# Modulated transformer block with Fourier mixing, attention, expert-choice MoE, final norm

A Trainium2 kernel in raw Bass, and a series of changes to it. Each change is traced through the code, then its result is given.

The kernel runs in three phases, each built from blocks with one instruction stream per engine, ordered by hand-placed semaphores. Phase a computes modulation, normalisation and projections; phase b computes Fourier mixing, attention and routing, and leaves token rows in `h2_d` and `acc_d`. Phase m picks 128 tokens for each of 16 experts, gathers them from `h2_d`, and runs every expert in four steps whose fp32 weights are loaded into `raw` and split into high and low parts by the scalar and vector engines. Gpsimd scatter-adds each expert's gated rows `ysc` into `acc_d`, one scatter waiting for the one before through `y_out`. At the end the sync engine reloads `acc_d` into `xa`, which reuses the bytes of `raw`; the scalar engine sums squares, gpsimd forms `rstd`, the vector engine scales by `fgain`, and the rows are stored to `out_d`.

## The inputs

The reference program's inputs, by name, type and shape:

~~~text
x: float32 [1, 1024, 1024]
c: float32 [1, 1024]
ctx: float32 [1, 256, 1024]
c_ctx: float32 [1024]
w_mod: float32 [1, 1024, 6144]
b_mod: float32 [1, 6144]
norm_mix_g: float32 [1, 1024]
norm_ffn_g: float32 [1, 1024]
w_in: float32 [1, 1024, 1536]
w_four: float32 [1, 4, 64, 64]
q_norm_g: float32 [1, 64]
k_norm_g: float32 [1, 64]
w_out: float32 [1, 1024, 1024]
w_router: float32 [1, 1024, 16]
w_gate: float32 [1, 16, 1024, 2048]
w_up: float32 [1, 16, 1024, 2048]
w_down: float32 [1, 16, 2048, 1024]
final_norm_g: float32 [1024]
~~~

## The kernel

This version passes the check below. Parts that the changes do not touch are left out, as marked.

~~~python
from contextlib import ExitStack
import numpy as np
import concourse.bass as bass
from concourse import mybir
P = 128
D = 1024
N = 1024
L = 256
HD = 64
NQ, NKV = 12, 4
REP = NQ // NKV
FG, FD = 4, 64
FW = FG * FD
QW, KW = NQ * HD, NKV * HD
IN = FW + QW + 2 * KW
QK = QW + KW
NH = NQ + NKV
E = 16
DE = 2048
CAP = 2 * N // E
GRID = 64
EPS = 1e-6
ROOT = float(D) ** 0.5
KD = D // P
TL, TC = N // P, L // P
TS = TL + TC
KEYS = N + L
HALF = N // 2
UC = 512
UM = 256
SCALE = HD ** -0.5 * HD
# ... lines 32 to 34 left out
ALU = mybir.AluOpType
ACT = mybir.ActivationFunctionType
AX = mybir.AxisListType.X
INPUTS = ["x", "c", "ctx", "c_ctx", "b_mod", "norm_mix_g", "norm_ffn_g", "w_four",
# ... lines 39 to 60 left out
def column_units(w, n):
    return w.reshape(KD, P, w.shape[1] // n, n).transpose(2, 1, 0, 3).reshape(w.shape[1] // n, P, KD * n)
# ... lines 63 to 66 left out
    return np.stack([g, u, d], axis=2)
def build(nc, a, out):
    ctx = ExitStack()
    def dram(name, shape, dt):
        return nc.dram_tensor(name, shape, dt, kind="Internal").ap()
    def sem(name):
        return ctx.enter_context(nc.semaphore(name))
    def sb(name, shape, dt=F32, where=ctx):
        return where.enter_context(nc.sbuf_tensor(name, shape, dt))
    x_d = a["x"].rearrange("b (t p) d -> (b t) p d", p=P)
    ctx_d = a["ctx"].rearrange("b (t p) d -> (b t) p d", p=P)
    out_d = out.rearrange("b (t p) d -> (b t) p d", p=P)
    w_mod, w_in = a["w_mod"], a["w_in"]
    def row(v):
        return v.partition_broadcast(P)
    q_d = dram("q_scratch", [TL, NQ, HD, 2 * P], F32)
    mod_d = dram("mod_scratch", [4 * D], F32)
    h2_d = dram("h2_scratch", [N, D], F32)
    acc_d = dram("acc_scratch", [N, D], F32)
    with ctx:
        psum = ctx.enter_context(nc.psum_tensor("banks", [P, 8, 512], F32))
        ident = sb("ident", [P, P])
        ones = sb("ones", [P, P])
        G1, SH2, SC2, G2 = range(4)
        eps_c = sb("eps_c", [P, 2])
        K = ExitStack()
        ks = sb("ks", [P, NKV, KEYS], F32R, K)
        vs = sb("vs", [P, TS, NKV, 2, HD], F32R, K)
        f_tok = sb("f_tok", [P, TL, FW], F32, K)
        unit_in = nc_phase_a(nc, sem, a, psum, ident, ones, eps_c, ks, vs, f_tok, q_d, mod_d, x_d, ctx_d, w_mod, w_in)
        y_t = sb("y_t", [P, 2, N], F32, K)
        rows = ctx.enter_context(nc.sbuf_tensor("rows", [P, 4, D], F32, side="right"))
        aff = ctx.enter_context(nc.sbuf_tensor("aff", [E, N], F32, side="right"))
        nc_phase_b(nc, ctx, sem, sb, a, K, psum, ident, ones, rows, aff, eps_c, ks, vs, f_tok, y_t,
                   q_d, mod_d, h2_d, acc_d, x_d)
        K.close()
        nc_phase_m(nc, ctx, sem, sb, a, psum, ident, rows, aff, eps_c, h2_d, acc_d, out_d, unit_in)
def after(eng, sem_, v):
    if not (isinstance(v, int) and v <= 0):
        eng.wait_ge(sem_, v)
def nc_phase_a(nc, sem, a, psum, ident, ones, eps_c, ks, vs, f_tok, q_d, mod_d, x_d, ctx_d, w_mod, w_in):
    KB = 1024
    base = (nc.sbuf_base + 63) // 64 * 64
    def at(name, shape, dt, off):
        return nc.alloc_sbuf_tensor_at(name, shape, dt, offset=base + off)
    NCH = IN // UC
    CW = KD * UC
    HALF_UNIT = KD * UM // 2
    RING = 3
# ... lines 116 to 152 left out
    NC_UNITS, NR_UNITS = 2 * D // UM, 4 * D // UM
    XT, PJ, QT, MB = 0, 2, 5, 7
    def lat(n):
        return n >= TC
    def qt_count(n):
        return min(n, TC) + 2 * max(n - TC, 0)
    def w_parts(c):
        return 2 * (2, 1, 0).index(c)
    ON_DVE = (2, 5, 7)
    ON_PE = tuple(u for u in range(NC_UNITS) if u not in ON_DVE)
    with nc.Block() as block:
        @block.sync
        def _(sp):
            for r, v in ((0, a["c"].rearrange("b (k p) -> (b k) p", p=P)), (KD, a["c_ctx"].rearrange("(k p) -> k p", p=P)),
                         (2 * KD, a["b_mod"][0][0:2 * D].rearrange("(k p) -> k p", p=P)),
                         (4 * KD, a["norm_mix_g"][0].rearrange("(k p) -> k p", p=P))):
                sp.dma_start(vec[r:r + v.shape[0], :], v).then_inc(s["small_in"], 16)
            for u in range(NC_UNITS):
                sp.dma_start(slot[u][:, :, :].rearrange("p k n -> p (k n)"), w_mod[u]).then_inc(unit_in[u], 16)
            for c in (2, 1, 0):
                sp.dma_start(w_raw[:, c, :, :].rearrange("p k n -> p (k n)"), w_in[c]).then_inc(w_raw_in[c], 16)
                if c == 2:
                    sp.dma_start(g_qk[:, 0, :], a["q_norm_g"][0].partition_broadcast(P)).then_inc(s["kv_tab"], 16)
                    sp.dma_start(g_qk[:, 1, :], a["k_norm_g"][0].partition_broadcast(P)).then_inc(s["kv_tab"], 16)
            sp.dma_start(rope[:, :, :, :].rearrange("p a t d -> p (a t d)"), a["rope"]).then_inc(s["rope_in"], 16)
            def load(i):
                if i < RING:
                    sp.wait_ge(s["unit_used"], len(ON_PE))
                    sp.wait_ge(s["first_used"], len(ON_DVE))
                else:
                    sp.wait_ge(s["mod_used"], i - RING + 1)
                u, half = 2 * (i // 4) + i % 2, i // 2 % 2
                sp.dma_start(ring[i % RING][:, :], w_mod[NC_UNITS + u][:, half * HALF_UNIT:(half + 1) * HALF_UNIT]).then_inc(ring_in[i % RING], 16)
            def row_store(n):
                sp.wait_ge(s["row_ev"], n + 1)
                sp.dma_start(mod_d[n * 2 * UM:(n + 1) * 2 * UM].unsqueeze(0), mrow[:, :]).then_inc(s["row_out"], 16)
            def store(n):
                sp.wait_ge(s["qlo_done"], qt_count(n + 1))
                for par in range(2):
                    rows_ = slice(par * HD, (par + 1) * HD)
                    if lat(n):
                        sp.dma_start(q_d[n - TC].rearrange("(j b) d n -> b d j n", b=2)[par],
                                     qst[rows_, 0:6, :, :].rearrange("p j a n -> p j (a n)").bitcast(F32)).then_inc(s["q_out"], 16)
                    for h in range(2):
                        sp.dma_start(ks[h * HD:(h + 1) * HD, par:NKV:2, n * P:(n + 1) * P].bitcast(F32), qst[rows_, 6:8, h, :].bitcast(F32)).then_inc(s["k_out"], 16)
            for n in range(TS + 2):
                for i in range(3) if TC <= n < TS else ():
                    load(4 * (n - TC) + i)
                if TC < n <= TS:
                    row_store(n - 1 - TC)
                if n >= 2:
                    store(n - 2)
                if TC <= n < TS:
                    load(4 * (n - TC) + 3)
            sp.wait_ge(s["row_out"], 16 * TL)
            sp.wait_ge(s["q_out"], 32 * TL)
            sp.wait_ge(s["k_out"], 64 * TS)
        @block.gpsimd
        def _(pool):
            pool.memset(ident[:, :], 0.0).then_inc(s["pool_order"], 1)
            pool.memset(ones[:, :], 1.0)
            pool.memset(eps_c[:, 0:1], -0.5)
            pool.memset(eps_c[:, 1:2], EPS * D)
            pool.wait_ge(s["pool_order"], 1)
            pool.affine_select(out=ident[:, :], in_=ident[:, :], compare_op=ALU.not_equal, fill=1.0,
                               base=0, pattern=[[-1, P]], channel_multiplier=1).then_inc(s["ident_done"], 1)
            pool.memset(ss[:, 2, :], -0.5)
            pool.memset(ss[:, 3, :], EPS * HD).then_inc(s["eps_done"], 1)
            pool.wait_ge(s["eps_done"], 1)
            def rstd(n):
                st = stat[:, n % 2, :]
                pool.wait_ge(s["ss_done"], n + 1)
                pool.tensor_tensor(st[:, 1:2], st[:, 0:1], eps_c[:, 1:2], ALU.add).then_inc(s["mean_done"], 1)
                pool.wait_ge(s["mean_done"], n + 1)
                pool.tensor_tensor(st[:, 2:3], st[:, 1:2], eps_c[:, 0:1], ALU.pow).then_inc(s["rstd_done"], 1)
            def squares(n):
                c0 = 0 if lat(n) else QW
                pool.wait_ge(s["ev2"], n + 1)
                after(pool, s["rope_done"], n)
                pool.tensor_tensor(sq[:, c0:QK], prj[:, c0:QK], prj[:, c0:QK], ALU.mult).then_inc(s["sq_done"], 1)
            def rstd16(n):
                h0 = 0 if lat(n) else NQ
                pool.wait_ge(s["ss16_done"], n + 1)
                pool.tensor_tensor(ss[:, 1, h0:NH], ss[:, 0, h0:NH], ss[:, 3, h0:NH], ALU.add).then_inc(s["eps_done"], 1)
                pool.wait_ge(s["eps_done"], n + 2)
                pool.tensor_tensor(ss[:, 0, h0:NH], ss[:, 1, h0:NH], ss[:, 2, h0:NH], ALU.pow).then_inc(s["rstd16_done"], 1)
            rstd(0)
            rstd(1)
            for n in range(TS + 1):
                if 1 < n + 1 < TS:
                    rstd(n + 1)
                if n >= 1:
                    squares(n - 1)
                    rstd16(n - 1)
        @block.scalar
        def _(act):
            def load_x(n):
                after(act, s["xT_done"], 2 * n)
                act.dma_start(xt[:, :], ctx_d[n] if n < TC else x_d[n - TC]).then_inc(s["x_in"], 16)
            def square(n):
                act.wait_ge(s["x_in"], 16 * (n + 1))
                after(act, s["xn_done"], n - 1)
                after(act, s["hf_done"], 2 * n if n != 1 else 0)
                act.activation(psum[:, XT:XT + 2, :].rearrange("p a n -> p (a n)"), xt[:, :], ACT.Square, accum_out=stat[:, n % 2, 0:1]).then_inc(s["ss_done"], 1)
            def normal(n):
                act.wait_ge(s["rstd_done"], n + 1)
                act.activation(xt[:, :], xt[:, :], ACT.Identity, scale=stat[:, n % 2, 2:3]).then_inc(s["xn_done"], 1)
            def turn(n, half):
                j = 0 if lat(n) else 1
                act.wait_ge(s["xT_done"], 2 * n + half + 1)
                if half == 0:
                    after(act, s["pj2"], n - 1)
                    if n == 0:
                        act.wait_ge(s["cols_done"], 2)
                for k in range(4 * half, 4 * half + 4):
                    i = act.activation(h_f[n % 2][:, k, :], psum[:, XT + half, k % 4 * P:(k % 4 + 1) * P], ACT.Identity,
                                       scale=mod_col[:, 0, j, k:k + 1], bias=mod_col[:, 1, j, k:k + 1])
                i.then_inc(s["hf_done"], 1)
# ... lines 271 to 303 left out
            def row(n):
                act.wait_ge(s["row_mm"], n + 1)
                after(act, s["row_out"], 16 * n)
                act.activation(mrow[:, :], psum[0:1, MB, :], ACT.Copy).then_inc(s["row_ev"], 1)
# ... lines 308 to 497 left out
            def turn(n, half):
                pe.wait_ge(s["xn_done"], n + 1)
                after(pe, s["hf_done"], 2 * (n - 1) + half + 1 if n > 0 else 0)
                for k in range(4 * half, 4 * half + 4):
                    i = pe.transpose(psum[:, XT + half, k % 4 * P:(k % 4 + 1) * P], xt[:, k * P:(k + 1) * P], ident[:, :])
                i.then_inc(s["xT_done"], 1)
# ... lines 504 to 527 left out
            def row(n):
                pe.wait_ge(s["mod_used"], 4 * n + 4)
                if n > 0:
                    pe.wait_ge(s["row_ev"], n)
                else:
                    pe.wait_ge(s["cols_done"], 2)
                pe.matmul(psum[0:1, MB, :], ones[:, 0:1], acc[:, :, :].rearrange("p a n -> p (a n)"), start=True, stop=True).then_inc(s["row_mm"], 1)
# ... lines 535 to 573 left out
def nc_phase_b(nc, ctx, sem, sb, a, K, psum, ident, ones, rows, aff, eps_c, ks, vs, f_tok, y_t,
               q_d, mod_d, h2_d, acc_d, x_d):
    G1, SH2, SC2, G2 = range(4)
    F = ExitStack()
    TH, HB = TL // 2, HALF // 2
# ... lines 579 to 589 left out
        def _(sp):
            for i in range(2):
                for h in range(2):
                    sp.dma_start(dft[:, i, 2 * h:2 * h + 2, :], a["dft"][i, h]).then_inc(dft_in[2 * i + h], 16)
        @block.vector
        def _(dve):
            for b, op in ((0, ALU.add), (1, ALU.subtract)):
                dve.tensor_tensor(pm[:, b, :, :], f_tok[:, 0:TH, :], f_tok[:, TH:TL, :], op).then_inc(s["pm_done"], 1)
            dve.memset(gt[:, :, 1, 0:1], 0.0)
            dve.memset(wf[:, :, :], 0.0).then_inc(s["wf_zero"], 1)
            for c in range(2):
                dve.wait_ge(s["ab_mm"], c + 1)
                dve.tensor_copy(ab[:, c, :, :].rearrange("p a n -> p (a n)"), psum[:, 4 + c, 0:3 * P]).then_inc(s["ab_done"], 1)
            for c in range(2):
                dve.wait_ge(s["y_mm"], 3 * c + 2)
                dve.tensor_copy(y_t[:, c, N - 2:HALF:-2], psum[:, 6 + c, 1:HB])
                dve.tensor_copy(y_t[:, c, N - 1:HALF:-2], psum[:, 6 + c, HB:HALF]).then_inc(s["y_done"], 1)
                dve.wait_ge(s["y_mm"], 3 * c + 3)
                dve.tensor_copy(y_t[:, c, HALF:HALF + 1], psum[:, 4 + c, 384:385]).then_inc(s["y_done"], 1)
        @block.scalar
        def _(act):
            act.dma_start(chan[:, :, :], a["chan"].rearrange("a p n -> p a n")).then_inc(s["chan_in"], 16)
            act.wait_ge(s["wf_zero"], 1)
            for g in range(FG):
                h = g % 2
                act.dma_start(wf[h * FD:(h + 1) * FD, g // 2, h * FD:(h + 1) * FD], a["w_four"][0, g]).then_inc(s["chan_in"], 16)
            for i in range(2):
                for c in range(2):
                    act.wait_ge(s["g_mm"], 2 * i + c + 1)
                    act.activation(gt[:, c, i, i:HALF], psum[:, 2 * c + i, i:HALF], ACT.Copy).then_inc(s["g_done"], 1)
                    if i == 1:
                        act.activation(mid[:, c:c + 1], psum[:, 2 * c + 1, 0:1], ACT.Copy).then_inc(s["mid_done"], 1)
            for c in range(2):
                act.wait_ge(s["y_mm"], 3 * c + 1)
                act.activation(y_t[:, c, 0:HALF].rearrange("p (j b) -> p b j", b=2),
                               psum[:, 2 * c, :].rearrange("p (b j) -> p b j", b=2), ACT.Copy).then_inc(s["y_done"], 1)
        @block.tensor
        def _(pe):
            for i in range(2):
                for c in range(2):
                    for b in range(2):
                        if i == 0:
                            pe.wait_ge(s["pm_done"], b + 1)
                        for t in range(TH):
                            if c == 0 and b == 0 and t % 2 == 0:
                                pe.wait_ge(dft_in[2 * i + t // 2], 16)
                            m = pe.matmul(psum[:, 2 * c + i, b * HB:(b + 1) * HB], pm[:, b, t, c * P:(c + 1) * P],
                                          dft[:, i, t, b * HB:(b + 1) * HB], start=(t == 0), stop=(t == TH - 1))
                    m.then_inc(s["g_mm"], 1)
                if i == 0:
                    pe.wait_ge(s["chan_in"], 16 * 5)
                    for c in range(2):
                        for j in range(3):
                            m = pe.matmul(psum[:, 4 + c, j * P:(j + 1) * P], chan[:, j, :], wf[:, c, :], start=True, stop=True)
                        m.then_inc(s["ab_mm"], 1)
            pe.wait_ge(s["ab_done"], 2)
            for c in range(2):
                pe.wait_ge(s["g_done"], 3 + c)
                pe.matmul(psum[:, 2 * c, :], ab[:, c, 0, :], gt[:, c, 0, :], start=True, stop=False)
                pe.matmul(psum[:, 2 * c, :], ab[:, c, 1, :], gt[:, c, 1, :], start=False, stop=True).then_inc(s["y_mm"], 1)
                pe.matmul(psum[:, 6 + c, 1:HALF], ab[:, c, 0, :], gt[:, c, 0, 1:HALF], start=True, stop=False)
                pe.matmul(psum[:, 6 + c, 1:HALF], ab[:, c, 2, :], gt[:, c, 1, 1:HALF], start=False, stop=True).then_inc(s["y_mm"], 1)
                pe.wait_ge(s["mid_done"], c + 1)
                pe.matmul(psum[:, 4 + c, 384:385], ab[:, c, 0, :], mid[:, c:c + 1], start=True, stop=True).then_inc(s["y_mm"], 1)
    F.close()
    B = ExitStack()
# ... lines 656 to 683 left out
    CH = [(0, 512), (512, 1024), (1024, KEYS)]
    NCH = len(CH)
    NS = NCH * NQ
    KT = TS
    NT = KT * NKV
    PTB, OB, MB = 4, 6, 7
# ... lines 690 to 692 left out
    def schedule(eng_step, eng):
        eng_step(0, False, True)
        eng_step(1, True, True)
        with eng.Fori(2, TL) as t:
            eng_step(t, True, True)
        eng_step(TL, True, False)
# ... lines 699 to 723 left out
    with nc.Block() as block:
# ... lines 725 to 762 left out
        def _(pool):
            def step(t, prev, cur):
# ... lines 765 to 769 left out
                for i in range(NQ):
                    if i in fl:
                        G = 4 * t + fl[i]
# ... lines 773 to 805 left out
        def _(act):
            def step(t, prev, cur):
                use = use_numbers(prev, cur)
                fl = flushes(prev, cur)
                for i in range(NQ):
                    its = items(i, prev, cur)
                    ex = behind(t, i, prev, cur)
                    for c in range(NCH + 1):
# ... lines 814 to 823 left out
                        if c == 0 and i in fl:
                            G = 4 * t + fl[i]
# ... lines 826 to 862 left out
        def _(dve):
            def step(t, prev, cur):
# ... lines 865 to 873 left out
                for i in range(NQ):
                    its = items(i, prev, cur)
                    for c in range(NCH + 1):
# ... lines 877 to 884 left out
                        if c < len(its):
                            k = its[c]
                            dve.wait_ge(s["hi_done"], NT * t + k + 1)
                            dve.tensor_tensor(ptl[:, k % 4, :], psum[:, PTB + k % 2, 0:REP * P], pth[:, k % 4, :].bitcast(F32),
                                              ALU.subtract).then_inc(s["lo_done"], 1)
                        if c == 0 and i in fl:
                            G = 4 * t + fl[i]
# ... lines 892 to 894 left out
                            after(dve, s["mix_done"], G)
                            dve.tensor_tensor(osum[h, :], psum[h, OB, 0:REP * P], oth[h, :], ALU.add).then_inc(s["osum_done"], 1)
                    if i % REP == 0 and behind(t, i, prev, cur):
                        tb, h = behind(t, i, prev, cur)
# ... lines 899 to 907 left out
                    if prev and i in (4, 5):
# ... lines 909 to 911 left out
                        if j == 0:
                            if isinstance(t, int) and t == 1:
                                dve.wait_ge(s["rows_done"], 1)
                            dve.wait_ge(s["x_in"], 16 * t)
                            after(dve, s["x2_out"], 16 * (t - 1))
                            after(dve, s["h2a"], t - 1)
                        dve.tensor_tensor(x2[:, c], psum[:, MB, :], rows[:, G1, c], ALU.mult).then_inc(s["misc_free"], 1)
                        dve.wait_ge(s["misc_free"], misc(t, use[f"OP{j}"]) + 1)
                        dve.tensor_tensor(x2[:, c], x2[:, c], xr[:, c], ALU.add).then_inc(s["x2_done"], 1)
                    if prev and i == 7:
                        dve.wait_ge(s["rstd_done"], t)
                        after(dve, s["h2_out"], 16 * (t - 1))
                        dve.scalar_tensor_tensor(out=h2[:, :], in0=x2[:, :], scalar=st2[:, 2:3], in1=rows[:, SC2, :],
                                                 op0=ALU.mult, op1=ALU.mult).then_inc(s["h2a"], 1)
                    if prev and i == 10:
                        dve.wait_ge(s["misc_mm"], misc(t, use["RT"]) + 1)
                        chain(dve.tensor_reduce(lg[:, 2, 1:2], psum[:, MB, 0:E], AX, ALU.max))
                        dve.tensor_scalar(st2[:, 3:4], lg[:, 2, 1:2], -1.0, None, ALU.mult).then_inc(s["neg_done"], 1)
                    if prev and i == 11:
                        dve.wait_ge(s["lexp"], t)
                        chain(dve.reciprocal(lg[:, 2, 2:3], lg[:, 2, 0:1]))
                        dve.tensor_scalar(lg[:, 0, :], lg[:, 1, :], lg[:, 2, 2:3], None, ALU.mult).then_inc(s["misc_free"], 1)
            schedule(step, dve)
        @block.tensor
        def _(pe):
            def step(t, prev, cur):
                use = use_numbers(prev, cur)
                fl = flushes(prev, cur)
                def times(k):
                    n = NT * t + k
                    g, kt = k // KT, k % KT
                    pe.wait_ge(s["lo_done"], n + 1)
                    if kt == 0:
                        after(pe, s["osum_done"], 4 * t + g)
# ... lines 946 to 951 left out
                for i in range(NQ):
                    its = items(i, prev, cur)
                    for c in range(NCH + 1):
# ... lines 955 to 968 left out
                        if c < len(its):
# ... lines 970 to 974 left out
                            if not (isinstance(t, int) and t == 0 and k < 2):
                                pe.wait_ge(s["lo_done"], n - 1)
                            for r in range(REP):
                                ins = pe.transpose(psum[:, PTB + k % 2, r * P:(r + 1) * P],
# ... lines 979 to 982 left out
                        if c == 0 and i in fl:
                            G = 4 * t + fl[i]
# ... lines 985 to 1004 left out
                            ins = pe.transpose(psum[:, MB, k * P:(k + 1) * P], h2[:, (4 * j + k) * P:(4 * j + k + 1) * P], ident[:, :])
                        ins.then_inc(s["misc_mm"], 1)
                    if prev and i == 10:
                        misc_free("RT")
                        for k in range(KD):
                            ins = pe.matmul(psum[:, MB, 0:E], h2t[:, k, :], wrt[:, k, :], start=(k == 0), stop=(k == KD - 1))
                        ins.then_inc(s["misc_mm"], 1)
                    if prev and i == 11:
                        misc_free("AF")
                        pe.transpose(psum[0:E, MB, 0:P], lg[:, 0, :], ident[:, :]).then_inc(s["misc_mm"], 1)
            schedule(step, pe)
    B.close()
def nc_phase_m(nc, ctx, sem, sb, a, psum, ident, rows, aff, eps_c, h2_d, acc_d, out_d, unit_in):
    G1, SH2, SC2, G2 = range(4)
    M = ExitStack()
    CH = KD * UC // 2
    NJ = DE // UC
    NK = UC // P
    w_exp = a["w_exp"]
    raw = [[sb(f"raw{w}{c}", [P, CH], F32, M) for c in range(2)] for w in range(3)]
    H2 = 32
    EH = H2 + E
    NH2 = N // 2
    cand = sb("cand", [EH, NH2], F32, M)
    top = sb("top", [EH, CAP], F32, M)
# ... lines 1030 to 1034 left out
    gcol = sb("gcol", [P, E], F32, M)
    idx_g = sb("idx_g", [P, 1], U32, M)
    idx_s = sb("idx_s", [P, 1], U32, M)
    gate_s = sb("gate_s", [P, 1], F32, M)
    xe = sb("xe", [P, D], F32, M)
    x_hi, x_lo = ([sb(f"x_{n}{i}", [P, KD, P], F32R, M) for i in range(2)] for n in ("hi", "lo"))
    w_hi, w_lo = ([[sb(f"w_{n}{i}{c}", [P, CH], F32R, M) for c in range(2)] for i in range(2)] for n in ("hi", "lo"))
    sil = sb("sil", [P, UC], F32, M)
    hid = sb("hid", [P, UC], F32, M)
    h_hi, h_lo = (sb(f"h_{n}", [P, NK, P], F32R, M) for n in ("hi", "lo"))
    d_hi, d_lo = ([sb(f"d_{n}{k}", [P, D], F32R, M) for k in range(NK)] for n in ("hi", "lo"))
    ysc = sb("ysc", [P, D], F32, M)
    carry = sb("carry", [P, 2], F32, M)
    fgain = sb("fgain", [P, D], F32, M)
    xa = [raw[t // 4][t // 2 % 2][:, t % 2 * D:(t % 2 + 1) * D] for t in range(TL)]
    sqj = raw[2][0][:, 0:D]
    fst = sb("fst", [P, TL, 3], F32, M)
    s = {n: sem("m_" + n) for n in (
        "top_order", "cand_zero", "cand_done", "merged", "carried", "top_done", "top_t", "cols_done", "idx_g", "x_in", "x_mm", "x_a", "x_b",
        "gate_mm", "up_mm", "sil_done", "hid_done", "ht_mm", "ht_done", "down_mm", "y_done", "y_out", "sel_done",
        "hi_done", "lo_done", "d_hi_done", "d_lo_done", "h_lo_done", "fg_in", "a_done", "mean", "rstd", "norm_done")}
    raw_in = [[sem(f"raw_in{w}{c}") for c in range(2)] for w in range(3)]
    NX = TL
    xa_in = unit_in
    xa_out = sem("xa_out")
    Y, HB, XB = 4, 6, 7
    def every(body, eng):
        body(0, 0, True, False)
        with eng.Fori(0, (E - 2) // 2) as pair:
            body(2 * pair + 1, 1, False, False)
            body(2 * pair + 2, 0, False, False)
        body(E - 1, (E - 1) % 2, False, True)
    def step_before(e, j):
        return (e, j - 1) if j > 0 else (e - 1, NJ - 1)
    def step_after(e, j):
        return (e, j + 1) if j < NJ - 1 else (e + 1, 0)
    with nc.Block() as block:
        @block.sync
        def _(sp):
            def load(e, j, w, c):
                st = NJ * e + j
                if w < 2:
                    after(sp, s["lo_done"], 4 * (st - 1) + 2 * w + c + 1 if not isinstance(st, int) or st > 0 else 0)
                else:
                    after(sp, s["d_lo_done"], NK * (st - 1) + 2 * c + 2 if not isinstance(st, int) or st > 0 else 0)
                sp.dma_start(raw[w][c][:, :], w_exp[e][j, w, c]).then_inc(raw_in[w][c], 16)
            def expert(e, par, first, last):
                for j in range(NJ):
                    for w in range(2):
                        load(e, j, w, 0)
                        load(e, j, w, 1)
                    if not (first and j == 0):
                        load(*step_before(e, j), 2, 0)
                        load(*step_before(e, j), 2, 1)
            sp.dma_start(fgain[:, :], a["final_norm_g"].partition_broadcast(P)).then_inc(s["fg_in"], 16)
            every(expert, sp)
            load(E - 1, NJ - 1, 2, 0)
            load(E - 1, NJ - 1, 2, 1)
            sp.wait_ge(s["y_out"], 16 * E)
            for t in range(TL):
                sp.dma_start(xa[t][:, :], acc_d.rearrange("(t p) d -> t p d", p=P)[t]).then_inc(xa_in[t], 16)
        @block.gpsimd
        def _(pool):
            pool.memset(cand[:, :], 0.0).then_inc(s["cand_zero"], 1)
            pool.wait_ge(s["cols_done"], 2)
            pool.memset(carry[:, :], 0.0).then_inc(s["carried"], 1)
            def carrier(n):
                pool.wait_ge(s["carried"], n + 1)
                pool.tensor_tensor(carry[:, 1:2], carry[:, 0:1], carry[:, 0:1], ALU.add).then_inc(s["carried"], 1)
            def gather(e):
                if isinstance(e, int) and e == 0:
                    pool.indirect_dma_start(out=xe[:, :], out_offset=None, in_=h2_d,
                                            in_offset=bass.IndirectOffsetOnAxis(ap=icol[:, 0:1], axis=0)).then_inc(s["x_in"], 16)
                    return
                pool.wait_ge(s["x_in"], 16 * e)
                pool.tensor_copy(idx_g[:, :], icol[:, bass.ds(e, 1)]).then_inc(s["idx_g"], 1)
                pool.wait_ge(s["idx_g"], e)
                after(pool, s["x_mm"], 2 * e)
                carrier(e - 1 if isinstance(e, int) and e < 3 else 2 * e - 3)
                pool.indirect_dma_start(out=xe[:, :], out_offset=None, in_=h2_d,
                                        in_offset=bass.IndirectOffsetOnAxis(ap=idx_g[:, 0:1], axis=0)).then_inc(s["x_in"], 16)
            def scatter(e):
                after(pool, s["y_out"], 16 * e)
                pool.tensor_copy(idx_s[:, :], icol[:, bass.ds(e, 1)])
                pool.tensor_copy(gate_s[:, :], gcol[:, bass.ds(e, 1)]).then_inc(s["sel_done"], 1)
                pool.wait_ge(s["sel_done"], e + 1)
                pool.wait_ge(s["y_done"], e + 1)
                carrier(2 * E - 4 + e - (E - 3) if isinstance(e, int) and e > E - 3 else 2 * e + 2)
                pool.indirect_dma_start(out=acc_d, out_offset=bass.IndirectOffsetOnAxis(ap=idx_s[:, 0:1], axis=0),
                                        in_=ysc[:, :], in_offset=None, compute_op=ALU.add).then_inc(s["y_out"], 16)
            gather(0)
            gather(1)
            gather(2)
            scatter(0)
            with pool.Fori(1, E - 2) as e:
                gather(e + 2)
                scatter(e)
            scatter(E - 2)
            scatter(E - 1)
            for t in range(TL):
                pool.wait_ge(s["a_done"], t + 1)
                pool.tensor_tensor(fst[:, t, 1:2], fst[:, t, 0:1], eps_c[:, 1:2], ALU.add).then_inc(s["mean"], 1)
                pool.wait_ge(s["mean"], t + 1)
                pool.tensor_tensor(fst[:, t, 2:3], fst[:, t, 1:2], eps_c[:, 0:1], ALU.pow).then_inc(s["rstd"], 1)
        @block.scalar
        def _(act):
            act.wait_ge(s["cand_zero"], 1)
            act.activation(cand[0:E, :], aff[:, 0:NH2], ACT.Copy).then_inc(s["cand_done"], 1)
            act.activation(cand[H2:EH, :], aff[:, NH2:N], ACT.Copy).then_inc(s["cand_done"], 1)
            def x_part(e, par, half):
                act.wait_ge(s["x_mm"], 2 * e + half + 1)
                after(act, s["up_mm"], 2 * NJ * (e - 1))
                bank = HB if isinstance(e, int) and e == 0 and half == 1 else XB
                act.activation(x_hi[par][:, 4 * half:4 * half + 4, :].rearrange("p k n -> p (k n)"), psum[:, bank, :], ACT.Copy).then_inc(s["x_a"], 1)
            def split(e, j, which, c):
                st = NJ * e + j
                act.wait_ge(raw_in[which][c], 16 * (st + 1))
                after(act, s["up_mm" if which else "gate_mm"], 2 * (st - 1) + c + 1 if not isinstance(st, int) or st > 0 else 0)
                act.activation(w_hi[which][c][:, :], raw[which][c][:, :], ACT.Copy).then_inc(s["hi_done"], 1)
            def gate(e, j):
                st = NJ * e + j
# ... lines 1156 to 1158 left out
            def turn(e, j):
                st = NJ * e + j
                act.wait_ge(s["ht_mm"], st + 1)
                after(act, s["down_mm"], NK * st)
                act.activation(h_hi[:, :, :].rearrange("p k n -> p (k n)"), psum[:, HB, :], ACT.Copy).then_inc(s["ht_done"], 1)
            def split_down(e, j):
                st = NJ * e + j
                for k in range(NK):
                    if k % 2 == 0:
                        act.wait_ge(raw_in[2][k // 2], 16 * (st + 1))
                    after(act, s["down_mm"], NK * (st - 1) + k + 1 if not isinstance(st, int) or st > 0 else 0)
                    act.activation(d_hi[k][:, :], raw[2][k // 2][:, k % 2 * D:(k % 2 + 1) * D], ACT.Copy).then_inc(s["d_hi_done"], 1)
            def expert(e, par, first, last):
                for j in range(NJ):
# ... lines 1173 to 1178 left out
                        x_part(e + 1, 1 - par, j - 1)
                    if not (last and j == NJ - 1):
                        for which in range(2):
                            split(*step_after(e, j), which, 0)
                            split(*step_after(e, j), which, 1)
            for which, c in ((0, 0), (0, 1), (1, 0), (1, 1)):
                split(0, 0, which, c)
            x_part(0, 0, 0)
            x_part(0, 0, 1)
            every(expert, act)
            split_down(E - 1, NJ - 1)
            turn(E - 1, NJ - 1)
            def store(t):
                act.wait_ge(s["norm_done"], t + 1)
                act.dma_start(out_d[t], xa[t][:, :]).then_inc(xa_out, 16)
            for t in range(TL):
                act.wait_ge(xa_in[t], 16 * 2)
                after(act, s["a_done"], t)
                act.activation(sqj[:, :], xa[t][:, :], ACT.Square, accum_out=fst[:, t, 0:1]).then_inc(s["a_done"], 1)
                if t >= 1:
                    store(t - 1)
            store(TL - 1)
            act.wait_ge(xa_out, 16 * NX)
        @block.vector
        def _(dve):
            dve.wait_ge(s["cand_done"], 2)
            for r in range(CAP // 8):
                v = slice(8 * r, 8 * r + 8)
                dve.max(top[:, v], cand[:, :]).then_inc(s["top_order"], 1)
                dve.wait_ge(s["top_order"], 2 * r + 1)
                dve.max_index(topi[:, v], top[:, v], cand[:, :])
                dve.match_replace(cand[:, :], top[:, v], cand[:, :], -1.0).then_inc(s["top_order"], 1)
                dve.wait_ge(s["top_order"], 2 * r + 2)
            dve.tensor_copy(rtop[:, CAP - 1::-1], top[:, :])
            dve.tensor_copy(rtopf[:, CAP - 1::-1], topi[:, :])
# ... lines 1214 to 1216 left out
            dve.tensor_copy(merge[:, 0, :], a_v)
            dve.tensor_scalar(merge[:, 2, :], b_i, float(NH2), None, ALU.add).then_inc(s["merged"], 1)
            dve.wait_ge(s["merged"], 1)
            dve.tensor_tensor(gcol[:, :], merge[:, 0, :], b_v, ALU.max).then_inc(s["cols_done"], 1)
            dve.tensor_tensor(merge[:, 1, :], merge[:, 0, :], b_v, ALU.is_ge)
            dve.tensor_tensor(merge[:, 3, :], a_i, merge[:, 2, :], ALU.subtract).then_inc(s["merged"], 1)
            dve.wait_ge(s["merged"], 2)
            dve.tensor_tensor(merge[:, 4, :], merge[:, 3, :], merge[:, 1, :], ALU.mult).then_inc(s["merged"], 1)
            dve.wait_ge(s["merged"], 3)
            dve.tensor_tensor(icol[:, :], merge[:, 4, :], merge[:, 2, :], ALU.add).then_inc(s["cols_done"], 1)
            def x_part(e, par, half):
                dve.wait_ge(s["x_a"], 2 * e + half + 1)
                k = slice(4 * half, 4 * half + 4)
                bank = HB if isinstance(e, int) and e == 0 and half == 1 else XB
                dve.tensor_tensor(x_lo[par][:, k, :].rearrange("p k n -> p (k n)"), psum[:, bank, :],
                                  x_hi[par][:, k, :].bitcast(F32).rearrange("p k n -> p (k n)"), ALU.subtract).then_inc(s["x_b"], 1)
            def split(e, j, which, c):
                dve.wait_ge(s["hi_done"], 4 * (NJ * e + j) + 2 * which + c + 1)
                dve.tensor_tensor(w_lo[which][c][:, :], raw[which][c][:, :],
                                  w_hi[which][c][:, :].bitcast(F32), ALU.subtract).then_inc(s["lo_done"], 1)
            def split_down(e, j):
                st = NJ * e + j
                for k in range(NK):
                    dve.wait_ge(s["d_hi_done"], NK * st + k + 1)
                    dve.tensor_tensor(d_lo[k][:, :], raw[2][k // 2][:, k % 2 * D:(k % 2 + 1) * D], d_hi[k][:, :].bitcast(F32),
                                      ALU.subtract).then_inc(s["d_lo_done"], 1)
            def turn(e, j):
                st = NJ * e + j
                dve.wait_ge(s["ht_done"], st + 1)
                dve.tensor_tensor(h_lo[:, :, :].rearrange("p k n -> p (k n)"), psum[:, HB, :],
                                  h_hi[:, :, :].bitcast(F32).rearrange("p k n -> p (k n)"), ALU.subtract).then_inc(s["h_lo_done"], 1)
            def hidden(e, j):
                st = NJ * e + j
                dve.wait_ge(s["sil_done"], st + 1)
                dve.wait_ge(s["up_mm"], 2 * st + 2)
                after(dve, s["ht_mm"], st)
                dve.tensor_tensor(hid[:, :], sil[:, :], psum[:, 2 * (j % 2) + 1, :], ALU.mult).then_inc(s["hid_done"], 1)
            def result(e):
                dve.wait_ge(s["down_mm"], NK * NJ * (e + 1))
                dve.wait_ge(s["sel_done"], e + 1)
                after(dve, s["y_out"], 16 * e)
                dve.scalar_tensor_tensor(out=ysc[:, :], in0=psum[:, Y:Y + 2, :].rearrange("p a n -> p (a n)"), scalar=gate_s[:, 0:1],
                                         in1=rows[:, G2, :], op0=ALU.mult, op1=ALU.mult).then_inc(s["y_done"], 1)
            def expert(e, par, first, last):
                for j in range(NJ):
# ... lines 1262 to 1270 left out
                        split(*step_after(e, j), 0, 1)
                    hidden(e, j)
                    if not (last and j == NJ - 1):
                        split(*step_after(e, j), 1, 0)
                        split(*step_after(e, j), 1, 1)
            for which in range(2):
                split(0, 0, which, 0)
                split(0, 0, which, 1)
                if which == 0:
                    x_part(0, 0, 0)
                    x_part(0, 0, 1)
            every(expert, dve)
            dve.wait_ge(s["fg_in"], 16)
            dve.tensor_scalar(fgain[:, :], fgain[:, :], ROOT, None, ALU.mult)
            split_down(E - 1, NJ - 1)
            turn(E - 1, NJ - 1)
            result(E - 1)
            for t in range(TL):
                dve.wait_ge(s["rstd"], t + 1)
                dve.scalar_tensor_tensor(out=xa[t][:, :], in0=xa[t][:, :], scalar=fst[:, t, 2:3], in1=fgain[:, :],
                                         op0=ALU.mult, op1=ALU.mult).then_inc(s["norm_done"], 1)
        @block.tensor
        def _(pe):
            pe.wait_ge(s["top_done"], 1)
            for b, src in enumerate((top, topf, rtop, rtopf)):
                pe.transpose(psum[:, b, 0:EH], src[:, :], ident[0:EH, 0:EH]).then_inc(s["top_t"], 1)
            def x_turn(e, half):
                if half == 0:
                    pe.wait_ge(s["x_in"], 16 * (e + 1))
                after(pe, s["x_b"], 2 * e + half - 1 if not (isinstance(e, int) and e == 0) else 0)
                if half == 0:
                    after(pe, s["x_b"], 2 * e)
                bank = HB if isinstance(e, int) and e == 0 and half == 1 else XB
                for k in range(4):
                    i = pe.transpose(psum[:, bank, k * P:(k + 1) * P], xe[:, (4 * half + k) * P:(4 * half + k + 1) * P], ident[:, :])
                i.then_inc(s["x_mm"], 1)
            def project(e, par, j, which):
                st = NJ * e + j
# ... lines 1309 to 1317 left out
                for k in range(KD):
                    if k % 4 == 0:
                        pe.wait_ge(s["lo_done"], 4 * st + 2 * which + k // 4 + 1)
                    hi, lo = (w[which][k // 4][:, (k % 4) * UC:(k % 4 + 1) * UC] for w in (w_hi, w_lo))
                    for x_, w_ in ((x_hi, hi), (x_hi, lo), (x_lo, hi)):
# ... lines 1323 to 1326 left out
            def turn(e, j):
                st = NJ * e + j
                pe.wait_ge(s["hid_done"], st + 1)
                after(pe, s["h_lo_done"], st)
                if isinstance(e, int) and e == 0 and j == 0:
                    pe.wait_ge(s["x_b"], 2)
                for k in range(NK):
                    i = pe.transpose(psum[:, HB, k * P:(k + 1) * P], hid[:, k * P:(k + 1) * P], ident[:, :])
                i.then_inc(s["ht_mm"], 1)
            def down(e, j):
                st = NJ * e + j
                pe.wait_ge(s["h_lo_done"], st + 1)
                if j == 0:
                    after(pe, s["y_done"], e)
                for k in range(NK):
                    pe.wait_ge(s["d_lo_done"], NK * st + k + 1)
                    for x_, w_ in ((h_hi, d_hi), (h_hi, d_lo), (h_lo, d_hi)):
                        for h in range(2):
# ... lines 1345 to 1364 left out
def kernel(**inputs):
# ... lines 1366 to 1370 left out
    for name, v in {**{n: inputs[n] for n in INPUTS}, "w_exp": experts, "w_mod": column_units(np.asarray(inputs["w_mod"])[0], UM),
# ... lines 1372 to 1374 left out
        args[name] = nc.dram_tensor(f"in_{name}", v.shape, mybir.dt.from_np(v.dtype), kind="ExternalInput").ap()
    out = nc.dram_tensor("out", (1, N, D), F32, kind="ExternalOutput").ap()
# ... lines 1377 to 1379 left out
~~~

## The check

Each version is built for the chip and then run in the instruction-level simulator with its race detector on. The run must end, and the outputs must be finite and agree with the reference within bounds. A version can fail by a data race (a PSUM bank conflict among them), a semaphore race, a deadlock, NaN or inf, wrong values, a read of memory that it has not written, or a refusal by the build. The simulator fills memory that was never written with NaN and refuses most reads of bytes that still belong to an earlier tile.

## Change 1, to the kernel above

~~~diff
--- before.py
+++ after.py
@@ -76,6 +76,7 @@
     x_d = a["x"].rearrange("b (t p) d -> (b t) p d", p=P)
     ctx_d = a["ctx"].rearrange("b (t p) d -> (b t) p d", p=P)
     out_d = out.rearrange("b (t p) d -> (b t) p d", p=P)
+    out_rows = out.rearrange("b n d -> (b n) d")
     w_mod, w_in = a["w_mod"], a["w_in"]
     def row(v):
         return v.partition_broadcast(P)
@@ -100,7 +101,7 @@
         nc_phase_b(nc, ctx, sem, sb, a, K, psum, ident, ones, rows, aff, eps_c, ks, vs, f_tok, y_t,
                    q_d, mod_d, h2_d, acc_d, x_d)
         K.close()
-        nc_phase_m(nc, ctx, sem, sb, a, psum, ident, rows, aff, eps_c, h2_d, acc_d, out_d, unit_in)
+        nc_phase_m(nc, ctx, sem, sb, a, psum, ident, rows, aff, eps_c, h2_d, acc_d, out_d, out_rows, unit_in)
 def after(eng, sem_, v):
     if not (isinstance(v, int) and v <= 0):
         eng.wait_ge(sem_, v)
@@ -1014,7 +1015,7 @@
                         pe.transpose(psum[0:E, MB, 0:P], lg[:, 0, :], ident[:, :]).then_inc(s["misc_mm"], 1)
             schedule(step, pe)
     B.close()
-def nc_phase_m(nc, ctx, sem, sb, a, psum, ident, rows, aff, eps_c, h2_d, acc_d, out_d, unit_in):
+def nc_phase_m(nc, ctx, sem, sb, a, psum, ident, rows, aff, eps_c, h2_d, acc_d, out_d, out_rows, unit_in):
     G1, SH2, SC2, G2 = range(4)
     M = ExitStack()
     CH = KD * UC // 2
@@ -1044,17 +1045,17 @@
     h_hi, h_lo = (sb(f"h_{n}", [P, NK, P], F32R, M) for n in ("hi", "lo"))
     d_hi, d_lo = ([sb(f"d_{n}{k}", [P, D], F32R, M) for k in range(NK)] for n in ("hi", "lo"))
     ysc = sb("ysc", [P, D], F32, M)
+    sqj = psum[:, 0:2, :].rearrange("p a n -> p (a n)")
     carry = sb("carry", [P, 2], F32, M)
     fgain = sb("fgain", [P, D], F32, M)
     xa = [raw[t // 4][t // 2 % 2][:, t % 2 * D:(t % 2 + 1) * D] for t in range(TL)]
-    sqj = raw[2][0][:, 0:D]
-    fst = sb("fst", [P, TL, 3], F32, M)
+    LAST = TL
+    fst = sb("fst", [P, TL + 1, 3], F32, M)
     s = {n: sem("m_" + n) for n in (
         "top_order", "cand_zero", "cand_done", "merged", "carried", "top_done", "top_t", "cols_done", "idx_g", "x_in", "x_mm", "x_a", "x_b",
         "gate_mm", "up_mm", "sil_done", "hid_done", "ht_mm", "ht_done", "down_mm", "y_done", "y_out", "sel_done",
-        "hi_done", "lo_done", "d_hi_done", "d_lo_done", "h_lo_done", "fg_in", "a_done", "mean", "rstd", "norm_done")}
+        "hi_done", "lo_done", "d_hi_done", "d_lo_done", "h_lo_done", "fg_in", "a_done", "mean", "rstd", "norm_done", "last_sum", "last_out")}
     raw_in = [[sem(f"raw_in{w}{c}") for c in range(2)] for w in range(3)]
-    NX = TL
     xa_in = unit_in
     xa_out = sem("xa_out")
     Y, HB, XB = 4, 6, 7
@@ -1136,6 +1137,12 @@
                 pool.tensor_tensor(fst[:, t, 1:2], fst[:, t, 0:1], eps_c[:, 1:2], ALU.add).then_inc(s["mean"], 1)
                 pool.wait_ge(s["mean"], t + 1)
                 pool.tensor_tensor(fst[:, t, 2:3], fst[:, t, 1:2], eps_c[:, 0:1], ALU.pow).then_inc(s["rstd"], 1)
+            pool.wait_ge(xa_out, 16 * TL)
+            pool.wait_ge(s["norm_done"], TL + 1)
+            carrier(2 * E - 1)
+            pool.indirect_dma_start(out=out_rows, out_offset=bass.IndirectOffsetOnAxis(ap=idx_s[:, 0:1], axis=0),
+                                    in_=ysc[:, :], in_offset=None).then_inc(s["last_out"], 16)
+            pool.wait_ge(s["last_out"], 16)
         @block.scalar
         def _(act):
             act.wait_ge(s["cand_zero"], 1)
@@ -1188,17 +1195,13 @@
             every(expert, act)
             split_down(E - 1, NJ - 1)
             turn(E - 1, NJ - 1)
-            def store(t):
-                act.wait_ge(s["norm_done"], t + 1)
-                act.dma_start(out_d[t], xa[t][:, :]).then_inc(xa_out, 16)
             for t in range(TL):
                 act.wait_ge(xa_in[t], 16 * 2)
                 after(act, s["a_done"], t)
-                act.activation(sqj[:, :], xa[t][:, :], ACT.Square, accum_out=fst[:, t, 0:1]).then_inc(s["a_done"], 1)
-                if t >= 1:
-                    store(t - 1)
-            store(TL - 1)
-            act.wait_ge(xa_out, 16 * NX)
+                act.activation(sqj, xa[t][:, :], ACT.Square, accum_out=fst[:, t, 0:1]).then_inc(s["a_done"], 1)
+            act.wait_ge(s["last_sum"], 1)
+            act.wait_ge(s["a_done"], TL)
+            act.activation(sqj, ysc[:, :], ACT.Square, accum_out=fst[:, LAST, 0:1]).then_inc(s["a_done"], 1)
         @block.vector
         def _(dve):
             dve.wait_ge(s["cand_done"], 2)
@@ -1280,15 +1283,26 @@
                     x_part(0, 0, 0)
                     x_part(0, 0, 1)
             every(expert, dve)
+            FIRST = 4
             dve.wait_ge(s["fg_in"], 16)
-            dve.tensor_scalar(fgain[:, :], fgain[:, :], ROOT, None, ALU.mult)
+            dve.tensor_scalar(fgain[:, :], fgain[:, :], ROOT, None, ALU.mult).then_inc(s["fg_in"], 16)
             split_down(E - 1, NJ - 1)
             turn(E - 1, NJ - 1)
+            def final(t, rows_):
+                dve.wait_ge(s["rstd"], t + 1)
+                if t == 0:
+                    dve.wait_ge(s["fg_in"], 32)
+                dve.scalar_tensor_tensor(out=rows_, in0=rows_, scalar=fst[:, t, 2:3], in1=fgain[:, :],
+                                         op0=ALU.mult, op1=ALU.mult).then_inc(s["norm_done"], 1)
+            for t in range(FIRST):
+                final(t, xa[t][:, :])
             result(E - 1)
-            for t in range(TL):
-                dve.wait_ge(s["rstd"], t + 1)
-                dve.scalar_tensor_tensor(out=xa[t][:, :], in0=xa[t][:, :], scalar=fst[:, t, 2:3], in1=fgain[:, :],
-                                         op0=ALU.mult, op1=ALU.mult).then_inc(s["norm_done"], 1)
+            dve.wait_ge(s["y_done"], E)
+            dve.wait_ge(s["x_in"], 16 * (E + 1))
+            dve.tensor_tensor(ysc[:, :], ysc[:, :], xe[:, :], ALU.add).then_inc(s["last_sum"], 1)
+            for t in range(FIRST, TL):
+                final(t, xa[t][:, :])
+            final(LAST, ysc[:, :])
         @block.tensor
         def _(pe):
             pe.wait_ge(s["top_done"], 1)
~~~

The change moves the first four final normalisations ahead of `result(E - 1)`, adds a separate path for the last expert's rows through `ysc` and `out_rows`, and removes the scalar engine's `store`. Two things are to be checked: whether `rstd` can reach 4 before `result(E - 1)` raises `y_done` to `E`, and whether `xa_out` is raised to the `16 * TL` that gpsimd waits for.

`final(0, xa[0][:, :])` on the vector engine waits for `rstd` at 1 and is issued before `result(E - 1)`. `rstd` is raised in gpsimd's `for t in range(TL):` loop, which follows `scatter(E - 1)`, a call the diff keeps. That scatter executes `pool.wait_ge(s["y_done"], e + 1)` with e = 15, so it needs 16, and the sixteenth increment belongs to `result(E - 1)`.

So `rstd` stays at 0. The vector engine waits for gpsimd's loop, gpsimd waits for `result(E - 1)`, and `result(E - 1)` stands behind the waiting `final(0, ...)`. The same scatter would bring `y_out` to 256, so the sync engine never loads `xa`, and the scalar engine waits for `xa_in[0]` at 32.

For `xa_out`, the diff removes `store` with its `.then_inc(xa_out, 16)` and adds no other increment, so gpsimd's wait for 128 could not be met either. That wait lies after the `rstd` loop, so the circle through `y_done` stops the machine first.

Verdict: it deadlocks.

Result: the version deadlocked.

~~~text
DeadlockException: Deadlock detected!
simulate(): machine quiescent with 7 timeline(s) still parked — deadlock:
  Core 0: PL waits for DVE, DVE waits for PL.
  The program has branches, so an instruction said to be still to come may never run.
  Core 0: PL is stuck at I-6844 (EventSemaphore, just before kernel.py:1104): m_y_done (Sem231) is 15 and must be >= 16. DVE I-8292 (TensorScalarPtr, kernel.py:1261) would add 1, but comes 6 instructions after I-8281, where DVE is stuck.
  Core 0: DVE is stuck at I-8281 (EventSemaphore, just before kernel.py:1295): m_rstd (Sem242) is 0 and must be >= 1. PL I-6852 (TensorTensor, kernel.py:1139) would add 1, but comes 5 instructions after I-6844, where PL is stuck; 7 more instructions would add to it.
[cut]
~~~

## Change 2, to the kernel above

This one passes the check and is taken as given; a later change starts from it.

~~~diff
--- before.py
+++ after.py
@@ -76,6 +76,7 @@
     x_d = a["x"].rearrange("b (t p) d -> (b t) p d", p=P)
     ctx_d = a["ctx"].rearrange("b (t p) d -> (b t) p d", p=P)
     out_d = out.rearrange("b (t p) d -> (b t) p d", p=P)
+    out_rows = out.rearrange("b n d -> (b n) d")
     w_mod, w_in = a["w_mod"], a["w_in"]
     def row(v):
         return v.partition_broadcast(P)
~~~

## Change 3, on top of change 2

~~~diff
--- before.py
+++ after.py
@@ -101,7 +101,7 @@
         nc_phase_b(nc, ctx, sem, sb, a, K, psum, ident, ones, rows, aff, eps_c, ks, vs, f_tok, y_t,
                    q_d, mod_d, h2_d, acc_d, x_d)
         K.close()
-        nc_phase_m(nc, ctx, sem, sb, a, psum, ident, rows, aff, eps_c, h2_d, acc_d, out_d, unit_in)
+        nc_phase_m(nc, ctx, sem, sb, a, psum, ident, rows, aff, eps_c, h2_d, acc_d, out_d, out_rows, unit_in)
 def after(eng, sem_, v):
     if not (isinstance(v, int) and v <= 0):
         eng.wait_ge(sem_, v)
@@ -1015,7 +1015,7 @@
                         pe.transpose(psum[0:E, MB, 0:P], lg[:, 0, :], ident[:, :]).then_inc(s["misc_mm"], 1)
             schedule(step, pe)
     B.close()
-def nc_phase_m(nc, ctx, sem, sb, a, psum, ident, rows, aff, eps_c, h2_d, acc_d, out_d, unit_in):
+def nc_phase_m(nc, ctx, sem, sb, a, psum, ident, rows, aff, eps_c, h2_d, acc_d, out_d, out_rows, unit_in):
     G1, SH2, SC2, G2 = range(4)
     M = ExitStack()
     CH = KD * UC // 2
@@ -1045,17 +1045,17 @@
     h_hi, h_lo = (sb(f"h_{n}", [P, NK, P], F32R, M) for n in ("hi", "lo"))
     d_hi, d_lo = ([sb(f"d_{n}{k}", [P, D], F32R, M) for k in range(NK)] for n in ("hi", "lo"))
     ysc = sb("ysc", [P, D], F32, M)
+    sqj = psum[:, 0:2, :].rearrange("p a n -> p (a n)")
     carry = sb("carry", [P, 2], F32, M)
     fgain = sb("fgain", [P, D], F32, M)
     xa = [raw[t // 4][t // 2 % 2][:, t % 2 * D:(t % 2 + 1) * D] for t in range(TL)]
-    sqj = raw[2][0][:, 0:D]
-    fst = sb("fst", [P, TL, 3], F32, M)
+    LAST = TL
+    fst = sb("fst", [P, TL + 1, 3], F32, M)
     s = {n: sem("m_" + n) for n in (
         "top_order", "cand_zero", "cand_done", "merged", "carried", "top_done", "top_t", "cols_done", "idx_g", "x_in", "x_mm", "x_a", "x_b",
         "gate_mm", "up_mm", "sil_done", "hid_done", "ht_mm", "ht_done", "down_mm", "y_done", "y_out", "sel_done",
-        "hi_done", "lo_done", "d_hi_done", "d_lo_done", "h_lo_done", "fg_in", "a_done", "mean", "rstd", "norm_done")}
+        "hi_done", "lo_done", "d_hi_done", "d_lo_done", "h_lo_done", "fg_in", "a_done", "mean", "rstd", "norm_done", "last_sum", "last_out")}
     raw_in = [[sem(f"raw_in{w}{c}") for c in range(2)] for w in range(3)]
-    NX = TL
     xa_in = unit_in
     xa_out = sem("xa_out")
     Y, HB, XB = 4, 6, 7
@@ -1091,9 +1091,14 @@
             every(expert, sp)
             load(E - 1, NJ - 1, 2, 0)
             load(E - 1, NJ - 1, 2, 1)
-            sp.wait_ge(s["y_out"], 16 * E)
+            sp.wait_ge(s["y_out"], 16 * (E - 1))
             for t in range(TL):
+                if t % 2 == 0:
+                    sp.wait_ge(s["lo_done"], 4 * (NJ * E - 1) + t // 2 + 1)
                 sp.dma_start(xa[t][:, :], acc_d.rearrange("(t p) d -> t p d", p=P)[t]).then_inc(xa_in[t], 16)
+            for t in range(TL):
+                sp.wait_ge(s["norm_done"], t + 1)
+                sp.dma_start(out_d[t], xa[t][:, :]).then_inc(xa_out, 16)
         @block.gpsimd
         def _(pool):
             pool.memset(cand[:, :], 0.0).then_inc(s["cand_zero"], 1)
@@ -1131,12 +1136,25 @@
                 gather(e + 2)
                 scatter(e)
             scatter(E - 2)
-            scatter(E - 1)
-            for t in range(TL):
+            pool.wait_ge(s["y_out"], 16 * (E - 1))
+            pool.tensor_copy(idx_s[:, :], icol[:, E - 1:E])
+            pool.tensor_copy(gate_s[:, :], gcol[:, E - 1:E]).then_inc(s["sel_done"], 1)
+            pool.wait_ge(s["sel_done"], E)
+            pool.wait_ge(s["x_mm"], 2 * E)
+            carrier(2 * E - 2)
+            pool.indirect_dma_start(out=xe[:, :], out_offset=None, in_=acc_d,
+                                    in_offset=bass.IndirectOffsetOnAxis(ap=idx_s[:, 0:1], axis=0)).then_inc(s["x_in"], 16)
+            for t in range(TL + 1):
                 pool.wait_ge(s["a_done"], t + 1)
                 pool.tensor_tensor(fst[:, t, 1:2], fst[:, t, 0:1], eps_c[:, 1:2], ALU.add).then_inc(s["mean"], 1)
                 pool.wait_ge(s["mean"], t + 1)
                 pool.tensor_tensor(fst[:, t, 2:3], fst[:, t, 1:2], eps_c[:, 0:1], ALU.pow).then_inc(s["rstd"], 1)
+            pool.wait_ge(xa_out, 16 * TL)
+            pool.wait_ge(s["norm_done"], TL + 1)
+            carrier(2 * E - 1)
+            pool.indirect_dma_start(out=out_rows, out_offset=bass.IndirectOffsetOnAxis(ap=idx_s[:, 0:1], axis=0),
+                                    in_=ysc[:, :], in_offset=None).then_inc(s["last_out"], 16)
+            pool.wait_ge(s["last_out"], 16)
         @block.scalar
         def _(act):
             act.wait_ge(s["cand_zero"], 1)
@@ -1195,11 +1213,10 @@
             for t in range(TL):
                 act.wait_ge(xa_in[t], 16 * 2)
                 after(act, s["a_done"], t)
-                act.activation(sqj[:, :], xa[t][:, :], ACT.Square, accum_out=fst[:, t, 0:1]).then_inc(s["a_done"], 1)
-                if t >= 1:
-                    store(t - 1)
-            store(TL - 1)
-            act.wait_ge(xa_out, 16 * NX)
+                act.activation(sqj, xa[t][:, :], ACT.Square, accum_out=fst[:, t, 0:1]).then_inc(s["a_done"], 1)
+            act.wait_ge(s["last_sum"], 1)
+            act.wait_ge(s["a_done"], TL)
+            act.activation(sqj, ysc[:, :], ACT.Square, accum_out=fst[:, LAST, 0:1]).then_inc(s["a_done"], 1)
         @block.vector
         def _(dve):
             dve.wait_ge(s["cand_done"], 2)
@@ -1281,15 +1298,26 @@
                     x_part(0, 0, 0)
                     x_part(0, 0, 1)
             every(expert, dve)
+            FIRST = 4
             dve.wait_ge(s["fg_in"], 16)
-            dve.tensor_scalar(fgain[:, :], fgain[:, :], ROOT, None, ALU.mult)
+            dve.tensor_scalar(fgain[:, :], fgain[:, :], ROOT, None, ALU.mult).then_inc(s["fg_in"], 16)
             split_down(E - 1, NJ - 1)
             turn(E - 1, NJ - 1)
+            def final(t, rows_):
+                dve.wait_ge(s["rstd"], t + 1)
+                if t == 0:
+                    dve.wait_ge(s["fg_in"], 32)
+                dve.scalar_tensor_tensor(out=rows_, in0=rows_, scalar=fst[:, t, 2:3], in1=fgain[:, :],
+                                         op0=ALU.mult, op1=ALU.mult).then_inc(s["norm_done"], 1)
+            for t in range(FIRST):
+                final(t, xa[t][:, :])
             result(E - 1)
-            for t in range(TL):
-                dve.wait_ge(s["rstd"], t + 1)
-                dve.scalar_tensor_tensor(out=xa[t][:, :], in0=xa[t][:, :], scalar=fst[:, t, 2:3], in1=fgain[:, :],
-                                         op0=ALU.mult, op1=ALU.mult).then_inc(s["norm_done"], 1)
+            dve.wait_ge(s["y_done"], E)
+            dve.wait_ge(s["x_in"], 16 * (E + 1))
+            dve.tensor_tensor(ysc[:, :], ysc[:, :], xe[:, :], ALU.add).then_inc(s["last_sum"], 1)
+            for t in range(FIRST, TL):
+                final(t, xa[t][:, :])
+            final(LAST, ysc[:, :])
         @block.tensor
         def _(pe):
             pe.wait_ge(s["top_done"], 1)
~~~

The change normalises rows while the last expert finishes, adds that expert's contribution in `ysc` to gathered `acc_d` rows, and writes those rows through `out_rows`. Two things are to be checked: whether each `acc_d` load into `xa` follows the last read of the `raw` bytes beneath it, and whether the indirect write of `ysc` lands after the plain stores to `out_d`.

`xa[t]` lies in `raw[t // 4][t // 2 % 2]`, so the eight tiles cover the four buffers of `raw[0]` and `raw[1]`, two tiles each. In the last step, 63, the final reader of `raw[which][c]` is the vector engine's `split`. It waits for the scalar engine's copy through `hi_done`, then raises `lo_done` to 4 * 63 + 2 * which + c + 1. The sync engine waits for 253, 254, 255 and 256 at t = 0, 2, 4 and 6, which is each buffer's own count. Its wait for `y_out` at 240 covers all 15 scatters, and the last expert no longer writes `acc_d`.

The sync engine's eight stores to `out_d` each add 16 to `xa_out`. Gpsimd waits for 128, which is reached only when all eight have given their full increment. `norm_done` at 9 covers `final(LAST, ysc[:, :])`, the ninth normalisation. Only then is the indirect write issued, so its rows replace the stored ones, and `pool.wait_ge(s["last_out"], 16)` awaits its completion.

Verdict: it passes the check.

Result: the version passed the check.

## Change 4, on top of change 3

~~~diff
--- before.py
+++ after.py
@@ -1149,12 +1149,6 @@
                 pool.tensor_tensor(fst[:, t, 1:2], fst[:, t, 0:1], eps_c[:, 1:2], ALU.add).then_inc(s["mean"], 1)
                 pool.wait_ge(s["mean"], t + 1)
                 pool.tensor_tensor(fst[:, t, 2:3], fst[:, t, 1:2], eps_c[:, 0:1], ALU.pow).then_inc(s["rstd"], 1)
-            pool.wait_ge(xa_out, 16 * TL)
-            pool.wait_ge(s["norm_done"], TL + 1)
-            carrier(2 * E - 1)
-            pool.indirect_dma_start(out=out_rows, out_offset=bass.IndirectOffsetOnAxis(ap=idx_s[:, 0:1], axis=0),
-                                    in_=ysc[:, :], in_offset=None).then_inc(s["last_out"], 16)
-            pool.wait_ge(s["last_out"], 16)
         @block.scalar
         def _(act):
             act.wait_ge(s["cand_zero"], 1)
@@ -1207,9 +1201,6 @@
             every(expert, act)
             split_down(E - 1, NJ - 1)
             turn(E - 1, NJ - 1)
-            def store(t):
-                act.wait_ge(s["norm_done"], t + 1)
-                act.dma_start(out_d[t], xa[t][:, :]).then_inc(xa_out, 16)
             for t in range(TL):
                 act.wait_ge(xa_in[t], 16 * 2)
                 after(act, s["a_done"], t)
~~~

The change removes gpsimd's closing waits and its indirect store of `ysc` through `out_rows`, along with the scalar block's `store` definition. Two things are to be checked: whether the rows named by `idx_s` still receive the last expert's contribution in `out`, and whether the stores counted by `xa_out` are still known to have landed when the kernel ends.

The eight stores to `out_d` carry `xa`, which was loaded from `acc_d` after `y_out` reached 240, so it holds fifteen experts. The sixteenth is added in `ysc`, and `final(LAST, ysc[:, :])` normalises it there. The deleted indirect DMA was the line that moved `ysc` to `out`. The rows named by `idx_s` therefore lack the last expert, which makes their values wrong.

Each of the sync engine's stores adds 16 to `xa_out` when it completes, 128 in all. The version it starts from has no scalar wait on `xa_out`, so the deleted `pool.wait_ge(xa_out, 16 * TL)` was the only one. The sync block ends by issuing these stores. The "DMA: Bandwidth & Descriptors" page of the Trainium skill states that only the full increment shows that data has landed.

The program now ends with no engine ordered behind any of the eight increments of `xa_out`, a semaphore race. The detector finds this within the run, while the wrong rows show only when outputs are compared afterwards.

Verdict: it fails with a semaphore race.

Result: the version failed with a semaphore race.

~~~text
SemaphoreRace: The program ends on core 0 but no engine of the core is ordered after these semaphore increments. Wait for each on core 0 before the program ends (a plain Pool drain also waits for Pool's own DMAs):
  semaphore $252 xa_out: SP (I-6747) (incremented it to 16), SP (I-6749) (incremented it to 32), SP (I-6751) (incremented it to 48), 4 more, and last SP (I-6761) (incremented it to 128)
~~~

## Change 5, on top of change 3

~~~diff
--- before.py
+++ after.py
@@ -1091,14 +1091,9 @@
             every(expert, sp)
             load(E - 1, NJ - 1, 2, 0)
             load(E - 1, NJ - 1, 2, 1)
-            sp.wait_ge(s["y_out"], 16 * (E - 1))
+            sp.wait_ge(s["y_out"], 16 * E)
             for t in range(TL):
-                if t % 2 == 0:
-                    sp.wait_ge(s["lo_done"], 4 * (NJ * E - 1) + t // 2 + 1)
                 sp.dma_start(xa[t][:, :], acc_d.rearrange("(t p) d -> t p d", p=P)[t]).then_inc(xa_in[t], 16)
-            for t in range(TL):
-                sp.wait_ge(s["norm_done"], t + 1)
-                sp.dma_start(out_d[t], xa[t][:, :]).then_inc(xa_out, 16)
         @block.gpsimd
         def _(pool):
             pool.memset(cand[:, :], 0.0).then_inc(s["cand_zero"], 1)
@@ -1207,9 +1202,6 @@
             every(expert, act)
             split_down(E - 1, NJ - 1)
             turn(E - 1, NJ - 1)
-            def store(t):
-                act.wait_ge(s["norm_done"], t + 1)
-                act.dma_start(out_d[t], xa[t][:, :]).then_inc(xa_out, 16)
             for t in range(TL):
                 act.wait_ge(xa_in[t], 16 * 2)
                 after(act, s["a_done"], t)
~~~

The change makes the sync engine wait for `y_out` at `16 * E` before loading `acc_d` into `xa`, and removes its `lo_done` waits, its stores to `out_d` and the scalar block's `store` definition. Two things are to be checked: whether `y_out` is raised `E` times by the scatters that remain, and whether `xa_out` still reaches the `16 * TL` that gpsimd awaits.

`y_out` rises in `scatter` alone, by 16 a call. Gpsimd calls `scatter(0)`, thirteen scatters under `with pool.Fori(1, E - 2) as e:`, and `scatter(E - 2)`: 15 calls, 240. The last expert's rows go through `ysc`, and the indirect DMAs outside `gather` and `scatter` raise `x_in` and `last_out`. The sync engine's wait for 16 * 16 = 256 therefore has no source for its last 16.

The `xa` loads behind that wait are never issued, so `xa_in[0]` keeps the 16 from phase a, and the scalar engine stops at `act.wait_ge(xa_in[t], 16 * 2)`. `a_done` stays at 0, gpsimd stops at `a_done` 1, `rstd` stays at 0, and the vector engine stops in `final(0, ...)`. Nothing behind these four waits raises `y_out`.

As for `xa_out`, the sync engine's stores are deleted and the scalar block calls no `store`, so gpsimd's wait for 128 could not be met either. Gpsimd never arrives there, because its wait on `a_done` comes earlier. The machine deadlocks on `y_out`.

Verdict: it deadlocks.

Result: the version deadlocked.

~~~text
DeadlockException: Deadlock detected!
simulate(): machine quiescent with 19 timeline(s) still parked — deadlock:
  core 0 I-6734: parked on SemWait { wait: SyncWait { sync_type: semaphore, id: 232, ant_name: Some("m_y_out"), wait_mode: sem_ge_imm, wait_value: Some(256), wait_reg: None }, receive_overhead_ns: 0 }
  core 0 I-6850: parked on SemWait { wait: SyncWait { sync_type: semaphore, id: 240, ant_name: Some("m_a_done"), wait_mode: sem_ge_imm, wait_value: Some(1), wait_reg: None }, receive_overhead_ns: 35 }
  core 0 I-6852: parked on DeviceAcquire { device: Engine { engine: Pool, component: WAIT_STAGE }, role: OTHER, parts: DeviceParts { mask: 65535, mode: 0 } }
  core 0 I-6854: parked on DeviceAcquire { device: Engine { engine: Pool, component: WAIT_STAGE }, role: OTHER, parts: DeviceParts { mask: 65535, mode: 0 } }
[cut]
~~~
